# Retuned piece-splitting, stick-breaking and retention order inside the mixer, and a rebalanced final output tail

A Trainium2 kernel in raw Bass, reviewed for correctness before it was run.

## The reference

~~~python
import jax, jax.numpy as jnp
from jax import lax
import numpy as np
D_MODEL = 1024
BATCH = 1
SEQ = 256
DEPTH = 2
N_META = 16
CHUNK = 128
RET_HEADS = 8
RET_DK = D_MODEL // (2 * RET_HEADS)
RET_DV = 2 * RET_DK
SB_HEADS = 8
SB_DH = D_MODEL // (2 * SB_HEADS)
D_FF = ((8 * D_MODEL // 3 + 255) // 256) * 256
ROPE_BASE = 10000.0
EPS = 1e-6
COL_SIZES = [RET_HEADS * RET_DK, RET_HEADS * RET_DK, RET_HEADS * RET_DV, RET_HEADS * RET_DV,
             SB_HEADS * SB_DH, SB_HEADS * SB_DH, SB_HEADS * SB_DH, D_MODEL, D_MODEL]
D_IN = int(sum(COL_SIZES))
SPLITS = [int(s) for s in np.cumsum(COL_SIZES)[:-1]]
kernel_name = "hybrid_retention_stickbreaking_macaron"
def rmsnorm(x, g):
    xf = x.astype(jnp.float32)
    r = lax.rsqrt(jnp.mean(xf * xf, axis=-1, keepdims=True) + EPS)
    return (xf * r).astype(x.dtype) * g
def swiglu(x, w_gu, w_down):
    a, b = jnp.split(x @ w_gu, 2, axis=-1)
    return (jax.nn.silu(a) * b) @ w_down
def rotary(t, pos):
    dh = t.shape[-1]
    freqs = ROPE_BASE ** (-jnp.arange(0, dh, 2, dtype=jnp.float32) / dh)
    ang = pos[:, None] * freqs[None, :]
    cos, sin = jnp.cos(ang), jnp.sin(ang)
    tf = t.astype(jnp.float32)
    t1, t2 = tf[..., : dh // 2], tf[..., dh // 2:]
    return jnp.concatenate([t1 * cos - t2 * sin, t1 * sin + t2 * cos], axis=-1).astype(t.dtype)
def retention(q, k, v, valid):
    B, H, L, dk = q.shape
    dv = v.shape[-1]
    N = L // CHUNK
    log_gamma = jnp.log(1.0 - 2.0 ** (-5.0 - jnp.arange(H, dtype=jnp.float32)))
    vmask = valid.astype(jnp.float32)[None, None, :, None]
    qf = q.astype(jnp.float32).reshape(B, H, N, CHUNK, dk)
    kf = (k.astype(jnp.float32) * vmask * dk ** -0.5).reshape(B, H, N, CHUNK, dk)
    vf = (v.astype(jnp.float32) * vmask).reshape(B, H, N, CHUNK, dv)
    idx = jnp.arange(CHUNK, dtype=jnp.float32)
    diff = idx[:, None] - idx[None, :]
    decay = jnp.where(diff >= 0, jnp.exp(log_gamma[:, None, None] * jnp.maximum(diff, 0.0)), 0.0)
    scores = jnp.einsum('bhncd,bhnsd->bhncs', qf, kf) * decay[None, :, None]
    o_intra = jnp.einsum('bhncs,bhnse->bhnce', scores, vf)
    k_decay = jnp.exp(log_gamma[:, None] * (CHUNK - 1 - idx)[None, :])
    kv = jnp.einsum('bhnsd,bhnse->bhnde', kf * k_decay[None, :, None, :, None], vf)
    chunk_decay = jnp.exp(log_gamma * CHUNK)[None, :, None, None]
    def step(R, kv_n):
        return R * chunk_decay + kv_n, R
    _, R_prev = lax.scan(step, jnp.zeros((B, H, dk, dv), jnp.float32), jnp.moveaxis(kv, 2, 0))
    R_prev = jnp.moveaxis(R_prev, 0, 2)
    q_decay = jnp.exp(log_gamma[:, None] * (idx + 1.0)[None, :])
    o_cross = jnp.einsum('bhncd,bhnde->bhnce', qf, R_prev) * q_decay[None, :, None, :, None]
    return (o_intra + o_cross).reshape(B, H, L, dv)
def stick_breaking(q, k, v, valid):
    B, H, L, dh = q.shape
    NB = L // CHUNK
    kf = k.astype(jnp.float32)
    vf = v.astype(jnp.float32)
    qb = jnp.moveaxis(q.astype(jnp.float32).reshape(B, H, NB, CHUNK, dh), 2, 0)
    kpos = jnp.arange(L)
    scale = dh ** -0.5
    def block(args):
        q_blk, n = args
        qpos = n * CHUNK + jnp.arange(CHUNK)
        z = jnp.einsum('bhqd,bhkd->bhqk', q_blk, kf) * scale
        mask = ((kpos[None, :] < qpos[:, None]) & valid[None, :])[None, None]
        log_1mb = jnp.where(mask, jax.nn.log_sigmoid(-z), 0.0)
        acc = lax.cumsum(log_1mb, axis=3, reverse=True) - log_1mb
        a = jnp.where(mask, jnp.exp(jax.nn.log_sigmoid(z) + acc), 0.0)
        return jnp.einsum('bhqk,bhkd->bhqd', a, vf)
    o = lax.map(block, (qb, jnp.arange(NB)))
    return jnp.moveaxis(o, 0, 2).reshape(B, H, L, dh)
def mixer(u, w_in, ret_gn, w_ret_proj, w_sb_proj, w_out, pos, valid):
    B, L, _ = u.shape
    rq, rk, rv, rg, sq, sk, sv, ga, gb = jnp.split(u @ w_in, SPLITS, axis=-1)
    def heads(t, n):
        return t.reshape(B, L, n, -1).transpose(0, 2, 1, 3)
    o_r = retention(rotary(heads(rq, RET_HEADS), pos), rotary(heads(rk, RET_HEADS), pos),
                    heads(rv, RET_HEADS), valid)
    mu = jnp.mean(o_r, axis=-1, keepdims=True)
    var = jnp.mean(jnp.square(o_r - mu), axis=-1, keepdims=True)
    o_r = ((o_r - mu) * lax.rsqrt(var + EPS)).transpose(0, 2, 1, 3).reshape(B, L, RET_HEADS * RET_DV)
    y_ret = (jax.nn.silu(rg) * (o_r.astype(u.dtype) * ret_gn)) @ w_ret_proj
    o_s = stick_breaking(heads(sq, SB_HEADS), heads(sk, SB_HEADS), heads(sv, SB_HEADS), valid)
    y_sb = o_s.transpose(0, 2, 1, 3).reshape(B, L, SB_HEADS * SB_DH).astype(u.dtype) @ w_sb_proj
    return (jax.nn.sigmoid(ga) * y_ret + jax.nn.sigmoid(gb) * y_sb) @ w_out
def setup_inputs(seed: int = 0) -> dict:
    key = jax.random.key(seed)
    ks = jax.random.split(key, 20)
    f32 = jnp.float32
    def w(k, shape, fan_in):
        return jax.random.normal(k, shape, f32) * fan_in ** -0.5
    def gain(k, shape):
        return 1.0 + 0.01 * jax.random.normal(k, shape, f32)
    return {
        "x": jax.random.normal(ks[0], (BATCH, SEQ, D_MODEL), f32),
        "meta": jax.random.normal(ks[1], (N_META, D_MODEL), f32),
        "ffn1_norm": gain(ks[2], (DEPTH, D_MODEL)),
        "ffn1_w_gu": w(ks[3], (DEPTH, D_MODEL, 2 * D_FF), D_MODEL),
        "ffn1_w_down": w(ks[4], (DEPTH, D_FF, D_MODEL), D_FF),
        "mix_norm": gain(ks[5], (DEPTH, D_MODEL)),
        "w_in": w(ks[6], (DEPTH, D_MODEL, D_IN), D_MODEL),
        "ret_gn": gain(ks[7], (DEPTH, RET_HEADS * RET_DV)),
        "w_ret_proj": w(ks[8], (DEPTH, RET_HEADS * RET_DV, D_MODEL), RET_HEADS * RET_DV),
        "w_sb_proj": w(ks[9], (DEPTH, SB_HEADS * SB_DH, D_MODEL), SB_HEADS * SB_DH),
        "w_out": w(ks[10], (DEPTH, D_MODEL, D_MODEL), D_MODEL),
        "ffn2_norm": gain(ks[11], (DEPTH, D_MODEL)),
        "ffn2_w_gu": w(ks[12], (DEPTH, D_MODEL, 2 * D_FF), D_MODEL),
        "ffn2_w_down": w(ks[13], (DEPTH, D_FF, D_MODEL), D_FF),
        "final_norm": gain(ks[14], (D_MODEL,)),
    }
def reference(x, meta, ffn1_norm, ffn1_w_gu, ffn1_w_down, mix_norm, w_in, ret_gn,
              w_ret_proj, w_sb_proj, w_out, ffn2_norm, ffn2_w_gu, ffn2_w_down, final_norm):
    B, S, D = x.shape
    pad = CHUNK - N_META
    h = jnp.concatenate([jnp.zeros((B, pad, D), x.dtype),
                         jnp.broadcast_to(meta.astype(x.dtype)[None], (B, N_META, D)), x], axis=1)
    L = S + CHUNK
    idx = jnp.arange(L)
    valid = idx >= pad
    pos = (idx - pad).astype(jnp.float32)
    for l in range(DEPTH):
        h = h + 0.5 * swiglu(rmsnorm(h, ffn1_norm[l]), ffn1_w_gu[l], ffn1_w_down[l])
        h = h + mixer(rmsnorm(h, mix_norm[l]), w_in[l], ret_gn[l], w_ret_proj[l],
                      w_sb_proj[l], w_out[l], pos, valid)
        h = h + 0.5 * swiglu(rmsnorm(h, ffn2_norm[l]), ffn2_w_gu[l], ffn2_w_down[l])
    h = rmsnorm(h, final_norm)
    return h[:, CHUNK:]
_drawn_inputs = setup_inputs
def setup_inputs(seed=0):
    import zlib
    import numpy as np
    out = dict(_drawn_inputs(seed))
    spreads = {}
    factors = {'ffn1_norm': 7.91, 'mix_norm': 5.114, 'ret_gn': 8.0, 'ffn2_norm': 8.0, 'final_norm': 5.756}
    for name, (base, spread) in spreads.items():
        noise = np.random.default_rng([zlib.crc32(name.encode()), seed]).standard_normal(out[name].shape)
        drawn = base * np.exp(spread * noise) if base else spread * noise
        out[name] = __import__('jax').numpy.asarray(drawn.astype(out[name].dtype))
    for name, factor in factors.items():
        out[name] = (out[name] * factor).astype(out[name].dtype)
    return out
~~~

## The kernel before

This version passed the check below.

Parts that the change does not touch are left out, as marked.

~~~python
from contextlib import ExitStack
import concourse.bass as bass
import numpy as np
from concourse import mybir
F32 = mybir.dt.float32
F32R = mybir.dt.float32r
ALU = mybir.AluOpType
ACT = mybir.ActivationFunctionType
P = 128
D = 1024
DEPTH = 2
N_META = 16
SEQ = 256
T = N_META + SEQ
HEADS = 8
DK = 64
DV = 128
D_FF = 2816
EPS = 1e-6
DC = D // P
FC = D_FF // P
ITERS = FC // 2
BLOCKS = 8
PIECE = BLOCKS * P
RING = 4
TOK = [(0, P), (P, P), (2 * P, T - 2 * P)]
TAIL, TAIL0 = T - 2 * P, 2 * P
TILES = TOK[:2]
SEG = [0, T]
SCORES = T + (T - P)
GU = 4 * ITERS
QUADS = 2
FFN = GU + QUADS * ITERS
U_Q, U_K, U_V, U_G, U_SK, U_SV, U_GB, U_Y = 0, 2, 4, 8, 12, 14, 22, 26
U_SQ = [16, 17]
U_GA = [18, 19, 20, 21]
W_IN_UNITS = [*range(12), 14, 15, 16, 17, 12, 13, *range(18, 26)]
Y_UNITS = [("r", 0), ("r", 1), ("r", 2), ("s", 0), ("s", 1), ("s", 2), ("r", 3), ("s", 3)]
Y_STEPS = [(j, kind, pr, half) for j, (kind, pr) in enumerate(Y_UNITS) for half in range(2 if kind == "r" else 1)]
Y_BANKS = [0, 2, 4]
S_Y = 2 * U_Y
S_OUT = S_Y + len(Y_STEPS)
MIX = S_OUT + 8
OUT_BANKS = [6, 4, 0, 2]
OUT_AFTER = [None, 5, 6, 7]
PER_LAYER = 2 * FFN + MIX
UNITS = U_Y - U_V + len(Y_UNITS)
PAIRS = DC // 2
ADDS = PAIRS - 1
RET0, SB0 = 24, 37
RET_TAIL, SB_TAIL = 20, 36
K_HI, K_HI_TURNED = [(10, 12), (26, 28)], [(11, 13), (30, 32)]
K_LO, K_LO_TURNED = [(14, 16), (28, 30)], [(16, 18), (36, 38)]
Q_HI, Q_LO = [(14, 15), (34, 40)], [(18, 20), (36, 42)]
SCORED = range(SB0, SB0 + 2 * HEADS, 2)
NEG = -2.0 ** 100
GAINS = (3 * DEPTH + 1) * DC
HALF = PIECE // 2
WARM = 5
STACKED = HEADS // 2
KEPT_MASKS = 1
OUT_TOK = [N_META, N_META + P]
C_COS, C_SIN, C_DECAY = 0, T, 2 * T
C_TAIL = C_DECAY + HEADS * T
C_ONES, C_IDENT, C_NEG, C_CUM, C_ALL, C_NEG_TAIL, C_CUM_TAIL, C_LAST = (P * i for i in range(8))
SQUARES = 8 * P
def trunk(nc, stream, h_in, gn_gains, tables, squares, h_out):
    with ExitStack() as ctx:
        def sb(name, shape, dt=F32):
            return ctx.enter_context(nc.sbuf_tensor(name, shape, dt))
        def sem(name):
            return ctx.enter_context(nc.semaphore(name))
# ... lines 73 to 82 left out
        RET_C, SB_C, MERGE_C = 0, 8, 12
# ... lines 84 to 140 left out
        bank = ctx.enter_context(nc.psum_tensor("bank", [P, 8, 512], F32))
# ... lines 142 to 181 left out
        MIX_SUM_BANK = 3
# ... lines 183 to 190 left out
        hi_ready, lo_ready, piece_done = sem("hi_ready"), sem("lo_ready"), sem("piece_done")
        gn_gains_in, table_in, squares_in = sem("gn_gains_in"), sem("table_in"), sem("squares_in")
        raw_first, hi_first, lo_first, x_half = sem("raw_first"), sem("hi_first"), sem("lo_first"), sem("x_half")
        h_loaded = [sem(f"h_loaded{p}") for p in range(PAIRS)]
        pads_ready, masks_ready, out_stored = sem("pads_ready"), sem("masks_ready"), sem("out_stored")
        gained, last_half, last_sq, last_sum, sums_done = (sem("gained"), sem("last_half"), sem("last_sq"),
                                                           sem("last_sum"), sem("sums_done"))
        turned, tok_ms, tok_rms, tok_r, out_ready = (sem("turned"), sem("tok_ms"), sem("tok_rms"), sem("tok_r"),
                                                     sem("out_ready"))
        out_halves = sem("out_halves")
        h_new, xh_ready, x_ready = sem("h_new"), sem("xh_ready"), sem("x_ready")
        sq_ready, ssq_added, ssq_joined, ssq_hi_ready, ssq_split, ssum_done = sem("sq_ready"), sem("ssq_added"), sem("ssq_joined"), sem("ssq_hi_ready"), sem("ssq_split"), sem("ssum_done")
        ms_ready, rms_ready, r_ready = sem("ms_ready"), sem("rms_ready"), sem("r_ready")
        gate_scaled, gate_act, up_gated = sem("gate_scaled"), sem("gate_act"), sem("up_gated")
        g_val, gh_ready, g_ready = sem("g_val"), sem("gh_ready"), sem("g_ready")
        unit_evicted, swapped, rot_cos, rot_sin, rotated = sem("unit_evicted"), sem("swapped"), sem("rot_cos"), sem("rot_sin"), sem("rotated")
        r_rotary, v_summed = sem("r_rotary"), sem("v_summed")
        v_turned, v_ready, rg_ready, sig_ready = sem("v_turned"), sem("v_ready"), sem("rg_ready"), sem("sig_ready")
        ret_scores, ret_decayed, ret_o, ro_ready = sem("ret_scores"), sem("ret_decayed"), sem("ret_o"), sem("ro_ready")
# ... lines 210 to 231 left out
        def _(sp_):
            def load(j, n):
                sp_.dma_start(raw[:, j, :], stream[n]).then_inc(raw_ready[j], 16)
            def load_h(p):
                c0, c1 = GAINS + 2 * p * T, GAINS + 2 * (p + 1) * T
                sp_.dma_start(gain_h[:, c0:c1], h_in[:, c0:c1]).then_inc(h_loaded[p], 16)
            sp_.dma_start(raw[:, 0, 0:HALF], stream[0, :, 0:HALF]).then_inc(raw_first, 16)
            sp_.dma_start(raw[:, 0, HALF:], stream[0, :, HALF:]).then_inc(raw_ready[0], 16)
            load(1, 1)
            load_h(2)
            load_h(3)
            load(2, 2)
            load(3, 3)
            sp_.dma_start(square[:, :], squares[:, 0:C_NEG]).then_inc(squares_in, 16)
            sp_.dma_start(staged, squares[:, C_NEG:SQUARES]).then_inc(squares_in, 16)
            for j in range(RING):
                sp_.wait_ge(lo_ready, j + 1)
                load(j, RING + j)
            sp_.dma_start(table[:, :], tables).then_inc(table_in, 16)
            sp_.dma_start(gn_gain[:, :, :], gn_gains).then_inc(gn_gains_in, 16)
            with sp_.Fori(2, DEPTH * PER_LAYER // RING) as i:
                for j in range(RING):
                    sp_.wait_ge(lo_ready, i * RING + (j - RING + 1))
                    load(j, i * RING + j)
            sp_.wait_ge(out_ready, 1)
            sp_.dma_start(h_out[0:P, 0:4 * P], out_tok[:, 0, 0:4 * P]).then_inc(out_stored, 16)
            sp_.wait_ge(out_halves, 1)
            sp_.dma_start(h_out[0:P, 4 * P:], out_tok[:, 0, 4 * P:]).then_inc(out_stored, 16)
            sp_.wait_ge(out_ready, 2)
            sp_.dma_start(h_out[P:2 * P, 0:4 * P], out_tok[:, 1, 0:4 * P]).then_inc(out_stored, 16)
            sp_.wait_ge(out_stored, 16 * 4)
        @block.gpsimd
        def _(pool):
            pool.memset(eps[:, :], EPS).then_inc(pads_ready, 1)
            pool.memset(rqz_tail[:, :, :, :], 0.0).then_inc(pads_ready, 1)
            pool.memset(sqz_tail[:, :, :, :], 0.0).then_inc(pads_ready, 1)
            pool.memset(sv_cols[:, :, :, :], 0.0).then_inc(pads_ready, 1)
            def add_squares(rnd, p):
                pool.wait_ge(sq_ready, rnd * PAIRS + (p + 1))
# ... lines 271 to 311 left out
        def _(eng):
# ... lines 313 to 346 left out
            def ffn(l, f):
# ... lines 348 to 374 left out
                for q in range(QUADS):
                    for c in range(ITERS):
# ... lines 377 to 379 left out
                        if not last or s + RING < FFN:
                            split_hi(base + (s + RING), (off + s) % RING)
            def rounded_output(l, hd, qf):
                f0 = DK * (hd % 2)
                eng.wait_ge(sbo_joined, l * HEADS + (hd + 1))
                eng.activation(gh[f0:f0 + DK, SB_C + hd // 2, qf:T], bank[f0:f0 + DK, 7, qf:T], ACT.Copy).then_inc(sbh_ready, 1)
            def mixer(l):
                base = l * PER_LAYER + FFN
                qf = first_query(l)
                for s in range(MIX):
                    if s >= S_OUT and s % 2:
                        take_h(l * 3 + 2, (s - S_OUT) // 2, qf)
                    if s not in SCORED:
                        split_hi(base + (s + RING), (FFN + s) % RING)
                    u = s // 2
                    if s == 1:
                        squares_hi(l * 3 + 1, 0)
                    if s == 2:
                        rms(l * 3 + 1, 0)
                    if s == 2 * U_V:
                        eng.preload_act_table_set("silu_and_others")
                    if s % 2 and u < U_V:
# ... lines 402 to 404 left out
                        for q in range(4):
                            a, b = 32 * q, 32 * (q ^ 1)
                            eng.activation(crossed[u % 2][b:b + 32, :, q0:T], bank[a:a + 32, unit_banks(u):unit_banks(u) + 2, q0:T],
                                           ACT.Copy).then_inc(swapped, 1)
                    k = s // 2 - 1 - U_SV
                    if s % 2 == 0 and 0 <= k < 2:
                        eng.wait_ge(v_turned, l * 6 + (4 + k + 1))
                        if k == 0:
                            eng.activation(sv[:, :, :], bank[:, 6, :].rearrange("p (i f) -> p i f", i=2), ACT.Copy).then_inc(v_ready, 1)
                        else:
                            for m in range(2):
                                eng.activation(value_part(m, False), turned_values(m), ACT.Copy).then_inc(sv_hi, 1)
                            eng.activation(sv_tail[:, :], bank[:, 7, 3 * P:4 * P], ACT.Copy).then_inc(sv_tail_ready, 1)
                    if s % 2 and U_G <= u < U_SK:
                        eng.wait_ge(unit_evicted, evicted(l, u))
                        c = 2 * (u - U_G)
                        eng.activation(rg[:, c:c + 2, qf:T], scl[:, :, qf:T], ACT.Silu).then_inc(rg_ready, 1)
                    if s == RET_TAIL + 2:
                        eng.wait_ge(ret_tail_o, l + 1)
                        eng.activation(ro_tail[:, :], bank[:, 5, P:2 * P], ACT.Copy).then_inc(ro_tail_ready, 1)
                    if s == RET0:
                        eng.preload_act_table_set("natural_log_exp_and_others")
                    if s == SB_TAIL:
                        eng.wait_ge(z_tail_done, l + 1)
                        eng.activation(sa_tail, bank[:, 7, 0:P], ACT.Abs).then_inc(sa_tail_step, 1)
                        eng.wait_ge(sa_tail_step, 3 * l + 1)
                        eng.activation(sa_tail, sa_tail, ACT.Exp, scale=-1.0).then_inc(sa_tail_step, 1)
                        eng.wait_ge(sa_tail_step, 3 * l + 2)
                        eng.activation(sa_tail, sa_tail, ACT.Ln, bias=1.0).then_inc(sa_tail_step, 1)
                    if s == SB_TAIL + 2:
                        eng.wait_ge(sums_tail_ready, l + 1)
                        eng.activation(weight_tail[:, :], bank[:, 7, 0:P], ACT.Exp).then_inc(pa_tail_ready, 1)
                    if s == SB_TAIL + 3:
                        eng.wait_ge(sbo_tail_done, l + 1)
                        eng.activation(so_tail[:, :], bank[:, 7, 2 * P:3 * P], ACT.Copy).then_inc(so_tail_ready, 1)
                    hd = (s - RET0 - 3) // 2
                    if (s - RET0) % 2 == 1 and 0 <= hd < HEADS:
                        eng.wait_ge(gated, l * HEADS + (hd + 1))
                        eng.activation(gh[:, RET_C + hd, qf:T], rn[:, qf:T], ACT.Copy).then_inc(rh_ready, 1)
                    hd = (s - RET0 - 1) // 2
                    if (s - RET0) % 2 == 1 and 0 <= hd < HEADS:
                        eng.wait_ge(ret_o_joined, l * HEADS + (hd + 1))
                        eng.activation(ro[:, qf:T], bank[:, 5, qf:T], ACT.Copy).then_inc(ro_ready, 1)
                        eng.activation(rs[:, qf:T], bank[:, 5, qf:T], ACT.Square).then_inc(rs_ready, 1)
                        eng.activation(rs_hi[:, qf:T], bank[:, 5, qf:T], ACT.Square).then_inc(rs_ready, 1)
                    hd = (s - RET0 - 2) // 2
                    if (s - RET0) % 2 == 0 and 0 <= hd < HEADS:
                        eng.wait_ge(ret_var, l * HEADS + (hd + 1))
                        eng.activation(rr[:, qf:T], bank[:, 5, qf:T], ACT.Ln, bias=eps[:, 0:1]).then_inc(ln_ready, 1)
                        eng.wait_ge(ln_ready, l * HEADS + (hd + 1))
                        eng.activation(rr[:, qf:T], rr[:, qf:T], ACT.Exp, scale=-0.5).then_inc(rr_ready, 1)
                    hd = (s - SB0) // 2
                    if (s - SB0) % 2 == 0 and 0 <= hd < HEADS:
                        eng.wait_ge(z_done, l * HEADS + (hd + 1))
                        eng.activation(sa[:, qf:], bank[:, 6, qf:SCORES], ACT.Abs).then_inc(sa_step, 1)
                        eng.wait_ge(sa_step, l * 3 * HEADS + (3 * hd + 1))
                        eng.activation(sa[:, qf:], sa[:, qf:], ACT.Exp, scale=-1.0).then_inc(sa_step, 1)
                        eng.wait_ge(sa_step, l * 3 * HEADS + (3 * hd + 2))
                        eng.activation(sa[:, qf:], sa[:, qf:], ACT.Ln, bias=1.0).then_inc(sa_step, 1)
                        split_hi(base + (s + RING), (FFN + s) % RING)
                    hd = (s - SB0 - 3) // 2
                    if (s - SB0) % 2 == 1 and 0 <= hd < HEADS:
                        if hd < STACKED:
                            rounded_output(l, hd, qf)
                        else:
                            f0 = DK * (hd % 2)
                            eng.wait_ge(sbo_done, l * HEADS + (hd + 1))
                            eng.activation(so_low[f0:f0 + DK, qf:T], bank[DK - f0:2 * DK - f0, 7, qf:T], ACT.Copy).then_inc(so_low_ready, 1)
                    hd = (s - SB0 - 1) // 2
                    if (s - SB0) % 2 == 1 and 0 <= hd < HEADS:
                        eng.wait_ge(cum_done, l * HEADS + (hd + 1))
                        eng.activation(pa[:, qf:], bank[:, 6, qf:SCORES], ACT.Exp).then_inc(pa_ready, 1)
                        if hd >= STACKED:
                            eng.activation(pa_hi[:, qf:], bank[:, 6, qf:SCORES], ACT.Exp).then_inc(pa_hi_ready, 1)
                        if KEPT_MASKS - 1 <= hd < HEADS - 1:
                            if hd == KEPT_MASKS - 1:
                                eng.wait_ge(masks_ready, 4)
                            eng.wait_ge(pa_ready, l * HEADS + (hd + 1))
                            if hd >= STACKED:
                                eng.wait_ge(pa_hi_ready, l * STACKED + (hd - STACKED + 1))
                            eng.activation(bank[:, 6, qf:SCORES], z_mask[:, qf:], ACT.Copy).then_inc(z_masked, 1)
                    hd = (s - SB0 - 3) // 2
                    if (s - SB0) % 2 == 1 and STACKED <= hd < HEADS:
                        rounded_output(l, hd, qf)
                    k = s - (SB0 + 2 * HEADS)
                    if 0 <= k < PAIRS:
                        for gate, unit in ((ga, U_GA[k]), (gb, U_GB + k)):
                            eng.wait_ge(unit_evicted, evicted(l, unit))
                            eng.activation(gate[:, 2 * k:2 * k + 2, qf:T], gate[:, 2 * k:2 * k + 2, qf:T],
                                           ACT.Sigmoid).then_inc(sig_ready, 1)
                    if S_Y <= s < S_OUT and Y_STEPS[s - S_Y][1] == "s":
                        k = Y_STEPS[s - S_Y][2]
                        eng.wait_ge(y_merged, l * PAIRS + (k + 1))
                        c = MERGE_C + 2 * k
                        eng.activation(gh[:, c:c + 2, qf:T], ga[:, 2 * k:2 * k + 2, qf:T], ACT.Copy).then_inc(yh_ready, 1)
                    if s == S_OUT - 1:
                        eng.preload_act_table_set("sqrt_and_others")
                    for branch, keys, queries in ((0, rk, sk), (1, sk, rk)):
                        for unit in range(2):
                            if s == K_HI[branch][unit]:
# ... lines 505 to 508 left out
                                for i, f0 in enumerate((0, DK)):
                                    eng.activation(stacks(gh, branch, unit, f0, i), keys_of(keys, unit, f0), ACT.Copy).then_inc(k_hi, 1)
                            if s == K_HI_TURNED[branch][unit]:
                                for i, f0 in enumerate((0, DK)):
                                    eng.activation(stacks(gl, branch, unit, DK - f0, i), keys_of(keys, unit, f0),
                                                   ACT.Copy).then_inc(k_stacked, 1)
                            if s == K_LO_TURNED[branch][unit]:
                                eng.wait_ge(k_lo, l * 8 + 4 * branch + 2 * (unit + 1))
# ... lines 517 to 532 left out
            for p in range(2):
                c0, c1 = (GAINS + 2 * p * T if p else 0), GAINS + 2 * (p + 1) * T
                eng.dma_start(gain_h[:, c0:c1], h_in[:, c0:c1]).then_inc(h_loaded[p], 16)
            eng.preload_act_table_set("sqrt_and_others")
            eng.wait_ge(raw_first, 16)
            eng.activation(w_hi[:, 0, 0:HALF], raw[:, 0, 0:HALF], ACT.Copy).then_inc(hi_first, 1)
            eng.wait_ge(h_loaded[0], 16)
            hi_of_h(0, 0, 0)
            eng.wait_ge(raw_ready[0], 16)
            eng.activation(w_hi[:, 0, HALF:], raw[:, 0, HALF:], ACT.Copy).then_inc(hi_ready, 1)
            eng.wait_ge(h_loaded[1], 16)
            hi_of_h(0, 1, 0)
# ... lines 545 to 550 left out
            squares_of_h(0, 0, 0)
            squares_of_h(0, 1, 0)
            split_hi(3, 3, first=True)
            squares_of_h(0, 2, 0)
            squares_of_h(0, 3, 0)
            eng.wait_ge(pads_ready, 1)
            layers(layer)
            eng.wait_ge(tok_ms, 1)
            eng.activation(r[:, 0:2], ms[:, 0:2], ACT.Sqrt).then_inc(tok_rms, 1)
            for i in range(2):
                eng.wait_ge(tok_r, 1)
                eng.wait_ge(turned, 3 + i)
                eng.activation(out_tok[:, i, 4 * P:], bank[:, 2 * i + 1, :], ACT.Copy, scale=ms[:, i:i + 1]).then_inc(out_halves, 1)
            eng.wait_ge(out_halves, 2)
            eng.dma_start(h_out[P:2 * P, 4 * P:], out_tok[:, 1, 4 * P:]).then_inc(out_stored, 16)
        @block.vector
        def _(eng):
            def split_lo(n, slot):
                eng.wait_ge(hi_ready, n + 1)
                eng.tensor_tensor(w_lo[:, slot, :], raw[:, slot, :], w_hi[:, slot, :].bitcast(F32),
                                  ALU.subtract).then_inc(lo_ready, 1)
            def lo_of_chunk(rnd, c, q0, done):
                eng.wait_ge(xh_ready, rnd * DC + (c + 1))
                eng.scalar_tensor_tensor(xl[:, c, q0:T], h[:, c, q0:T], gain[:, rnd, c:c + 1], xh[:, c, q0:T].bitcast(F32),
                                         ALU.mult, ALU.subtract).then_inc(done, 1)
            def lo_of_h(rnd, p, q0):
                lo_of_chunk(rnd, 2 * p, q0, x_half)
                lo_of_chunk(rnd, 2 * p + 1, q0, x_ready)
            def squares_lo(rnd, q0):
                eng.wait_ge(ssq_hi_ready, rnd)
                eng.tensor_tensor(ssq_lo[:, q0:T], ssq[:, 0, q0:T], ssq_hi[:, q0:T].bitcast(F32), ALU.subtract).then_inc(ssq_split, 1)
            def norm_factor(rnd, q0, b):
                eng.wait_ge(ssum_done, rnd + 1)
                eng.tensor_scalar(ms[:, q0:T], bank[:, b, q0:T], 1.0 / DC, EPS, ALU.mult, ALU.add).then_inc(ms_ready, 1)
                eng.wait_ge(rms_ready, rnd + 1)
                eng.reciprocal(r[:, q0:T], r[:, q0:T]).then_inc(r_ready, 1)
            def update_h(rnd, p, b, factor, q0, final=False):
                c = 2 * p
                eng.scalar_tensor_tensor(h[:, c:c + 2, q0:T], pair(b, q0), factor, h[:, c:c + 2, q0:T],
                                         ALU.mult, ALU.add).then_inc(h_new, 1)
                if final:
                    eng.wait_ge(h_new, (rnd - 1) * PAIRS + (p + 1))
# ... lines 593 to 675 left out
            def mixer(l):
# ... lines 677 to 694 left out
                for s in range(MIX):
# ... lines 696 to 698 left out
                    if s == 3:
                        norm_factor(l * 3 + 1, 0, MIX_SUM_BANK)
                        eng.wait_ge(r_ready, l * 3 + 2)
                        eng.tensor_tensor(r_cos, cos, r[:, :], ALU.mult).then_inc(r_rotary, 1)
                        eng.tensor_tensor(r_sin, sin, r[:, :], ALU.mult).then_inc(r_rotary, 1)
                        eng.wait_ge(r_rotary, 2 * l + 2)
                        times_cos(0)
# ... lines 706 to 709 left out
                    if (s - RET0) % 2 == 1 and 0 <= hd < HEADS:
                        eng.wait_ge(rr_ready, l * HEADS + (hd + 1))
                        if hd:
                            eng.wait_ge(ret_ready, l * HEADS + hd)
                        eng.tensor_tensor(rn[:, qf:T], ro[:, qf:T], rr[:, qf:T], ALU.mult).then_inc(rn_ready, 1)
                        eng.wait_ge(rn_ready, l * HEADS + (hd + 1))
                        eng.wait_ge(rg_ready, l * PAIRS + (hd // 2 + 1))
                        eng.scalar_tensor_tensor(rn[:, qf:T], rn[:, qf:T], gn_gain[:, bass.ds(l, 1), hd], rg[:, hd, qf:T],
                                                 ALU.mult, ALU.mult).then_inc(gated, 1)
                    hd = (s - RET0 - 4) // 2
                    if (s - RET0) % 2 == 0 and 0 <= hd < HEADS:
                        eng.wait_ge(rh_ready, l * HEADS + (hd + 1))
                        eng.tensor_tensor(gl[:, RET_C + hd, qf:T], rn[:, qf:T], gh[:, RET_C + hd, qf:T].bitcast(F32),
                                          ALU.subtract).then_inc(ret_ready, 1)
                    hd = (s - RET0 - 2) // 2
                    if (s - RET0) % 2 == 0 and 0 <= hd < HEADS:
                        eng.wait_ge(rs_ready, l * 2 * HEADS + 2 * (hd + 1))
                        eng.tensor_tensor(rs_lo[:, qf:T], rs[:, qf:T], rs_hi[:, qf:T].bitcast(F32), ALU.subtract).then_inc(rs_split, 1)
                    if s == SB_TAIL + 1:
                        eng.wait_ge(sa_tail_step, 3 * l + 3)
                        for whole_or_hi in (sp_tail, sp_tail_hi):
                            eng.scalar_tensor_tensor(whole_or_hi, bank[:, 7, 0:P], 0.0, sa_tail, ALU.max, ALU.add).then_inc(sp_tail_made, 1)
                        eng.wait_ge(sp_tail_made, 2 * l + 2)
                        eng.tensor_tensor(sp_tail_lo, sp_tail, sp_tail_hi.bitcast(F32), ALU.subtract).then_inc(sp_tail_ready, 1)
                    if s == SB_TAIL + 2:
                        eng.wait_ge(cum_tail_done, l + 1)
                        eng.tensor_copy(sums_tail[3 * P // 4:P, :], bank[3 * P // 4:P, 7, P:2 * P]).then_inc(sums_tail_ready, 1)
                        eng.wait_ge(sums_tail_ready, l + 1)
                    hd = (s - SB0 - 3) // 2
                    if (s - SB0) % 2 == 1 and STACKED <= hd < HEADS:
                        eng.wait_ge(pa_hi_ready, l * STACKED + (hd - STACKED + 1))
                        eng.tensor_tensor(pa_lo[:, qf:], pa[:, qf:], pa_hi[:, qf:].bitcast(F32), ALU.subtract).then_inc(pa_split, 1)
                    hd = (s - SB0 - 1) // 2
                    if (s - SB0) % 2 == 1 and 0 <= hd < HEADS:
                        eng.wait_ge(sa_step, l * 3 * HEADS + 3 * (hd + 1))
                        eng.tensor_tensor(sa[3 * P // 4:P, SCORES - TAIL:], sa[3 * P // 4:P, SCORES - TAIL:],
                                          sums_tail[3 * P // 4:P, TAIL * hd:TAIL * hd + TAIL], ALU.add).then_inc(sa_joined, 1)
                        eng.wait_ge(sa_joined, l * HEADS + (hd + 1))
                        for whole_or_hi in (sp, sp_hi):
                            eng.scalar_tensor_tensor(whole_or_hi[:, qf:], bank[:, 6, qf:SCORES], 0.0, sa[:, qf:],
                                                     ALU.max, ALU.add).then_inc(sp_made, 1)
                        eng.wait_ge(sp_made, l * 2 * HEADS + 2 * (hd + 1))
                        eng.tensor_tensor(sp_lo[:, qf:], sp[:, qf:], sp_hi[:, qf:].bitcast(F32), ALU.subtract).then_inc(sp_ready, 1)
                        split_lo(base + (s - 1 + RING), (FFN + s - 1) % RING)
                    hd = (s - SB0 - 4) // 2
                    if (s - SB0) % 2 == 0 and 0 <= hd < HEADS:
                        eng.wait_ge(sbh_ready, l * HEADS + (hd + 1))
                        c, f0 = SB_C + hd // 2, DK * (hd % 2)
                        eng.tensor_tensor(gl[f0:f0 + DK, c, qf:T], bank[f0:f0 + DK, 7, qf:T],
                                          gh[f0:f0 + DK, c, qf:T].bitcast(F32), ALU.subtract).then_inc(sb_ready, 1)
                    if S_Y < s < S_OUT:
                        j, kind, k, half = Y_STEPS[s - S_Y - 1]
                        if kind == "r" and half:
                            eng.wait_ge(sig_ready, l * 2 * PAIRS + (2 * k + 2))
                            c = 2 * k
                            eng.tensor_tensor(ga[:, c:c + 2, qf:T], pair(Y_BANKS[j % 3], qf), ga[:, c:c + 2, qf:T],
                                              ALU.mult).then_inc(unit_evicted, 1)
                    def merged_lo(k):
                        c = MERGE_C + 2 * k
                        eng.wait_ge(yh_ready, l * PAIRS + (k + 1))
                        eng.tensor_tensor(gl[:, c:c + 2, qf:T], ga[:, 2 * k:2 * k + 2, qf:T],
                                          gh[:, c:c + 2, qf:T].bitcast(F32), ALU.subtract).then_inc(y_ready, 1)
                    if S_Y < s < S_OUT and Y_STEPS[s - S_Y - 1][1] == "s":
                        merged_lo(Y_STEPS[s - S_Y - 1][2])
                    eng.wait_ge(piece_done, base + (s + 1))
                    if s % 2 and u < U_Y:
                        q0 = first_kept(u, qf)
# ... lines 777 to 843 left out
                    if (s - SB0) % 2 == 1 and 0 <= hd < HEADS:
# ... lines 845 to 848 left out
                        eng.tensor_tensor(bank[f0:f0 + DK, 7, TAIL0:T], bank[f0:f0 + DK, 7, TAIL0:T],
                                          so_tail[f0:f0 + DK, TAIL * hd:TAIL * hd + TAIL],
                                          ALU.add).then_inc(sbo_joined if hd < STACKED else so_added, 1)
                    for branch, keys, queries in ((0, rk, sk), (1, sk, rk)):
                        for unit in range(2):
                            if s == K_LO[branch][unit]:
                                eng.wait_ge(k_hi, l * 8 + 4 * branch + 2 * (unit + 1))
                                for i, f0 in enumerate((0, DK)):
                                    eng.tensor_tensor(stacks(gl, branch, unit, f0, i), keys_of(keys, unit, f0),
                                                      stacks(gh, branch, unit, f0, i).bitcast(F32), ALU.subtract).then_inc(k_lo, 1)
                            if s == Q_LO[branch][unit]:
                                eng.wait_ge(q_hi, l * 8 + 4 * branch + 2 * (unit + 1))
                                for i, f0 in enumerate((0, DK)):
                                    eng.tensor_tensor(qs[DK - f0:2 * DK - f0, 2 * unit:2 * unit + 2, i, qf:T],
                                                      pair_of(queries, 2 * unit)[f0:f0 + DK, :, qf:T],
                                                      qs[f0:f0 + DK, 2 * unit:2 * unit + 2, i, qf:T].bitcast(F32),
                                                      ALU.subtract).then_inc(q_ready, 1)
                    for n in [] if s == MIX - 2 else [s - 1, s] if s == MIX - 1 else [s]:
                        if n not in SCORED:
                            split_lo(base + (n + RING), (FFN + n) % RING)
                    hd = (s - SB0 - 3) // 2
                    if (s - SB0) % 2 == 1 and STACKED <= hd < HEADS:
                        f0 = DK * (hd % 2)
                        eng.wait_ge(so_added, l * STACKED + (hd - STACKED + 1))
                        eng.wait_ge(so_low_ready, l * STACKED + (hd - STACKED + 1))
                        eng.tensor_tensor(bank[f0:f0 + DK, 7, qf:T], bank[f0:f0 + DK, 7, qf:T], so_low[f0:f0 + DK, qf:T],
                                          ALU.add).then_inc(sbo_joined, 1)
                    if s == 2 * (U_SV + 2):
                        eng.wait_ge(sv_hi, 2 * l + 2)
                        for m in range(2):
                            eng.tensor_tensor(value_part(m, True), turned_values(m), value_part(m, False).bitcast(F32),
                                              ALU.subtract).then_inc(sv_split, 1)
                    k = s // 2 - 1 - U_V
                    if s % 2 == 0 and 0 <= k < 4:
                        turned = bank[:, 4, :].rearrange("p (i m f) -> p i m f", i=2, m=2)
                        eng.wait_ge(v_turned, l * 6 + (k + 1))
                        if k:
                            eng.wait_ge(v_ready, l * 5 + k)
                        eng.tensor_reduce(vsum[:, 0:2, :], turned, mybir.AxisListType.X, ALU.add).then_inc(v_summed, 1)
                        if k == 3:
                            eng.tensor_reduce(vsum[:, 2, 0:1], bank[:, 5, 3 * P:4 * P], mybir.AxisListType.X, ALU.add).then_inc(v_summed, 1)
                        eng.wait_ge(v_summed, l * 5 + (k + 1))
                        eng.scalar_tensor_tensor(rv[:, 0:2, 256 * k:256 * k + 256].rearrange("p i (m f) -> p i m f", m=2),
                                                 vsum[:, 0:2, :].unsqueeze(3).to_broadcast([P, 2, 2, P]), -1.0 / DV, turned,
                                                 ALU.mult, ALU.add).then_inc(v_ready, 1)
                        if k == 3:
                            eng.wait_ge(v_summed, l * 5 + 5)
                            eng.scalar_tensor_tensor(rv_tail[:, :], vsum[:, 2, 0:1].to_broadcast([P, P]), -1.0 / DV,
                                                     bank[:, 5, 3 * P:4 * P], ALU.mult, ALU.add).then_inc(rv_tail_ready, 1)
                    hd = (s - RET0) // 2
                    if (s - RET0) % 2 == 0 and 0 <= hd < HEADS:
# ... lines 900 to 903 left out
                        eng.tensor_tensor(dec[:, qf:T], bank[:, 4, qf:T], table[:, c + qf:c + T], ALU.mult).then_inc(ret_decayed, 1)
                        eng.tensor_tensor(dec[:, T:SCORES], bank[:, 4, T:SCORES], table[:, c:c + T - P], ALU.mult).then_inc(ret_decayed, 1)
                    if s == RET_TAIL:
                        eng.wait_ge(ret_tail_scores, l + 1)
                        eng.tensor_tensor(weight_tail[:, :], bank[:, 5, 0:P], table[:, C_TAIL:C_TAIL + P],
                                          ALU.mult).then_inc(ret_tail_decayed, 1)
            def layer(l):
                ffn(l, 0)
# ... lines 912 to 915 left out
            eng.tensor_tensor(w_lo[:, 0, 0:HALF], raw[:, 0, 0:HALF], w_hi[:, 0, 0:HALF].bitcast(F32),
                              ALU.subtract).then_inc(lo_first, 1)
            eng.wait_ge(h_loaded[0], 16)
            lo_of_chunk(0, 0, 0, x_half)
            lo_of_chunk(0, 1, 0, x_ready)
            eng.wait_ge(hi_ready, 1)
            eng.tensor_tensor(w_lo[:, 0, HALF:], raw[:, 0, HALF:], w_hi[:, 0, HALF:].bitcast(F32),
                              ALU.subtract).then_inc(lo_ready, 1)
            eng.wait_ge(h_loaded[1], 16)
            lo_of_h(0, 1, 0)
            split_lo(1, 1)
            eng.wait_ge(h_loaded[2], 16)
            lo_of_h(0, 2, 0)
            eng.wait_ge(h_loaded[3], 16)
            lo_of_h(0, 3, 0)
            split_lo(2, 2)
            split_lo(3, 3)
            layers(layer)
            eng.wait_ge(sums_done, 1)
            eng.tensor_scalar(ms[:, 0:2], bank[:, 4, 0:2], 1.0 / DC, EPS, ALU.mult, ALU.add).then_inc(tok_ms, 1)
            eng.wait_ge(tok_rms, 1)
            eng.reciprocal(ms[:, 0:2], r[:, 0:2]).then_inc(tok_r, 1)
            for i in range(2):
                eng.wait_ge(tok_r, 1)
                eng.wait_ge(turned, 1 + i)
                eng.tensor_scalar(out_tok[:, i, 0:4 * P], bank[:, 2 * i, :], ms[:, i:i + 1], None, ALU.mult).then_inc(out_ready, 1)
        @block.tensor
        def _(pe):
            pe.wait_ge(g_ready, 1)
            for i in range(WARM):
                pe.matmul(bank[:, 7, 0:SEQ], gv[:, 0, 0:P], gv[:, 0, 0:SEQ], start=True, stop=True)
            def in_passes(n, blocks, turns, waits):
                for part, bs, wait in waits:
                    wait()
                    for b in bs:
# ... lines 951 to 1328 left out
def kernel(**inputs):
# ... lines 1330 to 1343 left out
    args = [nc.dram_tensor(name, v.shape, mybir.dt.from_np(v.dtype), kind="ExternalInput").ap()
            for name, v in arrays.items()]
    out = nc.dram_tensor("out", (SEQ, D), F32, kind="ExternalOutput").ap()
# ... lines 1347 to 1350 left out
~~~

## The change

The change shortens the two places where ScalarE and VectorE hold up the mixer. The softplus chain of each stick-breaking head moves ahead of part of the retention work of the same step. The high and low weight splits are deferred only from step 43 on, and rounding of the first four heads follows the next head's exponential. At the end, VectorE copies the first transposed halves out of PSUM while the norm sums are still running, then scales them in SBUF. The last 512 columns of token tile 1 are shared between ScalarE and VectorE so that both finish sooner.

~~~diff
--- before.py
+++ after.py
@@ -51,9 +51,10 @@
 RET_TAIL, SB_TAIL = 20, 36
 K_HI, K_HI_TURNED = [(10, 12), (26, 28)], [(11, 13), (30, 32)]
 K_LO, K_LO_TURNED = [(14, 16), (28, 30)], [(16, 18), (36, 38)]
 Q_HI, Q_LO = [(14, 15), (34, 40)], [(18, 20), (36, 42)]
-SCORED = range(SB0, SB0 + 2 * HEADS, 2)
+LATE_HI = range(SB0 + 6, SB0 + 2 * HEADS, 2)
+LATE_LO = range(SB0 + 6, SB0 + 2 * HEADS + 1, 2)
 NEG = -2.0 ** 100
 GAINS = (3 * DEPTH + 1) * DC
 HALF = PIECE // 2
 WARM = 5
@@ -196,9 +197,9 @@
         gained, last_half, last_sq, last_sum, sums_done = (sem("gained"), sem("last_half"), sem("last_sq"),
                                                            sem("last_sum"), sem("sums_done"))
         turned, tok_ms, tok_rms, tok_r, out_ready = (sem("turned"), sem("tok_ms"), sem("tok_rms"), sem("tok_r"),
                                                      sem("out_ready"))
-        out_halves = sem("out_halves")
+        out_halves, out_moved = sem("out_halves"), sem("out_moved")
         h_new, xh_ready, x_ready = sem("h_new"), sem("xh_ready"), sem("x_ready")
         sq_ready, ssq_added, ssq_joined, ssq_hi_ready, ssq_split, ssum_done = sem("sq_ready"), sem("ssq_added"), sem("ssq_joined"), sem("ssq_hi_ready"), sem("ssq_split"), sem("ssum_done")
         ms_ready, rms_ready, r_ready = sem("ms_ready"), sem("rms_ready"), sem("r_ready")
         gate_scaled, gate_act, up_gated = sem("gate_scaled"), sem("gate_act"), sem("up_gated")
@@ -254,12 +255,12 @@
                     sp_.wait_ge(lo_ready, i * RING + (j - RING + 1))
                     load(j, i * RING + j)
             sp_.wait_ge(out_ready, 1)
             sp_.dma_start(h_out[0:P, 0:4 * P], out_tok[:, 0, 0:4 * P]).then_inc(out_stored, 16)
+            sp_.wait_ge(out_ready, 2)
+            sp_.dma_start(h_out[P:2 * P, 0:4 * P], out_tok[:, 1, 0:4 * P]).then_inc(out_stored, 16)
             sp_.wait_ge(out_halves, 1)
             sp_.dma_start(h_out[0:P, 4 * P:], out_tok[:, 0, 4 * P:]).then_inc(out_stored, 16)
-            sp_.wait_ge(out_ready, 2)
-            sp_.dma_start(h_out[P:2 * P, 0:4 * P], out_tok[:, 1, 0:4 * P]).then_inc(out_stored, 16)
             sp_.wait_ge(out_stored, 16 * 4)
         @block.gpsimd
         def _(pool):
             pool.memset(eps[:, :], EPS).then_inc(pads_ready, 1)
@@ -388,9 +389,9 @@
                 qf = first_query(l)
                 for s in range(MIX):
                     if s >= S_OUT and s % 2:
                         take_h(l * 3 + 2, (s - S_OUT) // 2, qf)
-                    if s not in SCORED:
+                    if s not in LATE_HI:
                         split_hi(base + (s + RING), (FFN + s) % RING)
                     u = s // 2
                     if s == 1:
                         squares_hi(l * 3 + 1, 0)
@@ -440,8 +441,18 @@
                     hd = (s - RET0 - 3) // 2
                     if (s - RET0) % 2 == 1 and 0 <= hd < HEADS:
                         eng.wait_ge(gated, l * HEADS + (hd + 1))
                         eng.activation(gh[:, RET_C + hd, qf:T], rn[:, qf:T], ACT.Copy).then_inc(rh_ready, 1)
+                    hd = (s - SB0) // 2
+                    if (s - SB0) % 2 == 0 and 0 <= hd < HEADS:
+                        eng.wait_ge(z_done, l * HEADS + (hd + 1))
+                        eng.activation(sa[:, qf:], bank[:, 6, qf:SCORES], ACT.Abs).then_inc(sa_step, 1)
+                        eng.wait_ge(sa_step, l * 3 * HEADS + (3 * hd + 1))
+                        eng.activation(sa[:, qf:], sa[:, qf:], ACT.Exp, scale=-1.0).then_inc(sa_step, 1)
+                        eng.wait_ge(sa_step, l * 3 * HEADS + (3 * hd + 2))
+                        eng.activation(sa[:, qf:], sa[:, qf:], ACT.Ln, bias=1.0).then_inc(sa_step, 1)
+                        if s in LATE_HI:
+                            split_hi(base + (s + RING), (FFN + s) % RING)
                     hd = (s - RET0 - 1) // 2
                     if (s - RET0) % 2 == 1 and 0 <= hd < HEADS:
                         eng.wait_ge(ret_o_joined, l * HEADS + (hd + 1))
                         eng.activation(ro[:, qf:T], bank[:, 5, qf:T], ACT.Copy).then_inc(ro_ready, 1)
@@ -452,22 +463,11 @@
                         eng.wait_ge(ret_var, l * HEADS + (hd + 1))
                         eng.activation(rr[:, qf:T], bank[:, 5, qf:T], ACT.Ln, bias=eps[:, 0:1]).then_inc(ln_ready, 1)
                         eng.wait_ge(ln_ready, l * HEADS + (hd + 1))
                         eng.activation(rr[:, qf:T], rr[:, qf:T], ACT.Exp, scale=-0.5).then_inc(rr_ready, 1)
-                    hd = (s - SB0) // 2
-                    if (s - SB0) % 2 == 0 and 0 <= hd < HEADS:
-                        eng.wait_ge(z_done, l * HEADS + (hd + 1))
-                        eng.activation(sa[:, qf:], bank[:, 6, qf:SCORES], ACT.Abs).then_inc(sa_step, 1)
-                        eng.wait_ge(sa_step, l * 3 * HEADS + (3 * hd + 1))
-                        eng.activation(sa[:, qf:], sa[:, qf:], ACT.Exp, scale=-1.0).then_inc(sa_step, 1)
-                        eng.wait_ge(sa_step, l * 3 * HEADS + (3 * hd + 2))
-                        eng.activation(sa[:, qf:], sa[:, qf:], ACT.Ln, bias=1.0).then_inc(sa_step, 1)
-                        split_hi(base + (s + RING), (FFN + s) % RING)
                     hd = (s - SB0 - 3) // 2
                     if (s - SB0) % 2 == 1 and 0 <= hd < HEADS:
-                        if hd < STACKED:
-                            rounded_output(l, hd, qf)
-                        else:
+                        if hd >= STACKED:
                             f0 = DK * (hd % 2)
                             eng.wait_ge(sbo_done, l * HEADS + (hd + 1))
                             eng.activation(so_low[f0:f0 + DK, qf:T], bank[DK - f0:2 * DK - f0, 7, qf:T], ACT.Copy).then_inc(so_low_ready, 1)
                     hd = (s - SB0 - 1) // 2
@@ -483,9 +483,9 @@
                             if hd >= STACKED:
                                 eng.wait_ge(pa_hi_ready, l * STACKED + (hd - STACKED + 1))
                             eng.activation(bank[:, 6, qf:SCORES], z_mask[:, qf:], ACT.Copy).then_inc(z_masked, 1)
                     hd = (s - SB0 - 3) // 2
-                    if (s - SB0) % 2 == 1 and STACKED <= hd < HEADS:
+                    if (s - SB0) % 2 == 1 and 0 <= hd < HEADS:
                         rounded_output(l, hd, qf)
                     k = s - (SB0 + 2 * HEADS)
                     if 0 <= k < PAIRS:
                         for gate, unit in ((ga, U_GA[k]), (gb, U_GB + k)):
@@ -556,13 +556,14 @@
             eng.wait_ge(pads_ready, 1)
             layers(layer)
             eng.wait_ge(tok_ms, 1)
             eng.activation(r[:, 0:2], ms[:, 0:2], ACT.Sqrt).then_inc(tok_rms, 1)
-            for i in range(2):
+            for i, c1 in enumerate((DC * P, 6 * P)):
                 eng.wait_ge(tok_r, 1)
                 eng.wait_ge(turned, 3 + i)
-                eng.activation(out_tok[:, i, 4 * P:], bank[:, 2 * i + 1, :], ACT.Copy, scale=ms[:, i:i + 1]).then_inc(out_halves, 1)
+                eng.activation(out_tok[:, i, 4 * P:c1], bank[:, 2 * i + 1, 0:c1 - 4 * P], ACT.Copy, scale=ms[:, i:i + 1]).then_inc(out_halves, 1)
             eng.wait_ge(out_halves, 2)
+            eng.wait_ge(out_ready, 3)
             eng.dma_start(h_out[P:2 * P, 4 * P:], out_tok[:, 1, 4 * P:]).then_inc(out_stored, 16)
         @block.vector
         def _(eng):
             def split_lo(n, slot):
@@ -720,12 +721,8 @@
                     if (s - RET0) % 2 == 0 and 0 <= hd < HEADS:
                         eng.wait_ge(rh_ready, l * HEADS + (hd + 1))
                         eng.tensor_tensor(gl[:, RET_C + hd, qf:T], rn[:, qf:T], gh[:, RET_C + hd, qf:T].bitcast(F32),
                                           ALU.subtract).then_inc(ret_ready, 1)
-                    hd = (s - RET0 - 2) // 2
-                    if (s - RET0) % 2 == 0 and 0 <= hd < HEADS:
-                        eng.wait_ge(rs_ready, l * 2 * HEADS + 2 * (hd + 1))
-                        eng.tensor_tensor(rs_lo[:, qf:T], rs[:, qf:T], rs_hi[:, qf:T].bitcast(F32), ALU.subtract).then_inc(rs_split, 1)
                     if s == SB_TAIL + 1:
                         eng.wait_ge(sa_tail_step, 3 * l + 3)
                         for whole_or_hi in (sp_tail, sp_tail_hi):
                             eng.scalar_tensor_tensor(whole_or_hi, bank[:, 7, 0:P], 0.0, sa_tail, ALU.max, ALU.add).then_inc(sp_tail_made, 1)
@@ -749,9 +746,14 @@
                             eng.scalar_tensor_tensor(whole_or_hi[:, qf:], bank[:, 6, qf:SCORES], 0.0, sa[:, qf:],
                                                      ALU.max, ALU.add).then_inc(sp_made, 1)
                         eng.wait_ge(sp_made, l * 2 * HEADS + 2 * (hd + 1))
                         eng.tensor_tensor(sp_lo[:, qf:], sp[:, qf:], sp_hi[:, qf:].bitcast(F32), ALU.subtract).then_inc(sp_ready, 1)
+                    if s - 1 in LATE_LO:
                         split_lo(base + (s - 1 + RING), (FFN + s - 1) % RING)
+                    hd = (s - RET0 - 2) // 2
+                    if (s - RET0) % 2 == 0 and 0 <= hd < HEADS:
+                        eng.wait_ge(rs_ready, l * 2 * HEADS + 2 * (hd + 1))
+                        eng.tensor_tensor(rs_lo[:, qf:T], rs[:, qf:T], rs_hi[:, qf:T].bitcast(F32), ALU.subtract).then_inc(rs_split, 1)
                     hd = (s - SB0 - 4) // 2
                     if (s - SB0) % 2 == 0 and 0 <= hd < HEADS:
                         eng.wait_ge(sbh_ready, l * HEADS + (hd + 1))
                         c, f0 = SB_C + hd // 2, DK * (hd % 2)
@@ -863,9 +865,9 @@
                                                       pair_of(queries, 2 * unit)[f0:f0 + DK, :, qf:T],
                                                       qs[f0:f0 + DK, 2 * unit:2 * unit + 2, i, qf:T].bitcast(F32),
                                                       ALU.subtract).then_inc(q_ready, 1)
                     for n in [] if s == MIX - 2 else [s - 1, s] if s == MIX - 1 else [s]:
-                        if n not in SCORED:
+                        if n not in LATE_LO:
                             split_lo(base + (n + RING), (FFN + n) % RING)
                     hd = (s - SB0 - 3) // 2
                     if (s - SB0) % 2 == 1 and STACKED <= hd < HEADS:
                         f0 = DK * (hd % 2)
@@ -930,16 +932,21 @@
             lo_of_h(0, 3, 0)
             split_lo(2, 2)
             split_lo(3, 3)
             layers(layer)
+            for i in range(2):
+                eng.wait_ge(turned, 1 + i)
+                eng.tensor_copy(out_tok[:, i, 0:4 * P], bank[:, 2 * i, :]).then_inc(out_moved, 1)
             eng.wait_ge(sums_done, 1)
             eng.tensor_scalar(ms[:, 0:2], bank[:, 4, 0:2], 1.0 / DC, EPS, ALU.mult, ALU.add).then_inc(tok_ms, 1)
             eng.wait_ge(tok_rms, 1)
             eng.reciprocal(ms[:, 0:2], r[:, 0:2]).then_inc(tok_r, 1)
+            eng.wait_ge(tok_r, 1)
+            eng.wait_ge(out_moved, 2)
             for i in range(2):
-                eng.wait_ge(tok_r, 1)
-                eng.wait_ge(turned, 1 + i)
-                eng.tensor_scalar(out_tok[:, i, 0:4 * P], bank[:, 2 * i, :], ms[:, i:i + 1], None, ALU.mult).then_inc(out_ready, 1)
+                eng.tensor_scalar(out_tok[:, i, 0:4 * P], out_tok[:, i, 0:4 * P], ms[:, i:i + 1], None, ALU.mult).then_inc(out_ready, 1)
+            eng.wait_ge(turned, 4)
+            eng.tensor_scalar(out_tok[:, 1, 6 * P:], bank[:, 3, 2 * P:], ms[:, 1:2], None, ALU.mult).then_inc(out_ready, 1)
         @block.tensor
         def _(pe):
             pe.wait_ge(g_ready, 1)
             for i in range(WARM):
~~~

## The check

The check is the build for the chip, then a run in the instruction-level simulator with its race detector on. The run must end, and the outputs must be finite and agree with the reference within bounds. The ways it can end:

A. it passes
B. a data race: two accesses to the same memory (SBUF, PSUM or DRAM) that nothing orders, a PSUM bank conflict among them
C. a semaphore race: a wait that different increments can meet, or an increment or clear that is not ordered with a wait and can change what the wait sees
D. deadlock or hang: instructions wait on each other for ever, whether the build finds the cycle, the simulator stops, or the run times out
E. NaN or inf turns up in an output or on the way
F. wrong values: finite, but they differ from the reference by more than the check allows
G. a read of memory that was never written or still holds another tile's data, or an access out of bounds
H. the build refuses the kernel: no space, an operand or instruction that the hardware rules do not allow, or a check of the builder such as low-precision accumulation
I. the chip stops the program with an error

## The review, before the run

**Final tail, bank 3 (least trusted).** Before the change, ScalarE read banks 1 and 3, VectorE read banks 0 and 2, and no bank was shared.

Now ScalarE at `i = 1` reads `bank[:, 2 * i + 1, 0:c1 - 4 * P]`, which is bank 3, columns 0–255, on all partitions. VectorE reads `bank[:, 3, 2 * P:]`, columns 256–511 of the same bank and partitions.

- ScalarE waits for `tok_r` ≥ 1 and `turned` ≥ 4. VectorE waits for `turned` ≥ 4 after its own scalings.
- Neither waits for the other. `out_halves` is not awaited by VectorE, and `out_ready` ≥ 3 is awaited only before the DMA.
- The rough cost formulas make overlap likely. After `tok_r`, ScalarE spends about (172+512)/1.2 = 570 ns on bank 1, then about 360 ns on bank 3. VectorE spends about 2 × 330 ns on the SBUF scalings, then about 390 ns on bank 3. Both are in bank 3 from about 0.65 to 0.93 µs.

The Trainium skill's PSUM page says that two engines on one bank and quadrant collide even when both read and their columns are disjoint. The columns do not overlap, so a byte-level race check would stay silent; a bank-level check would object. Elsewhere the visible code keeps the engines apart. `so_low` reads the other 64 partitions, and ScalarE waits for `sums_tail_ready` before reading bank 7.

**Tail counts.**
- `out_moved` reaches 2 and is awaited at 2.
- `out_ready` reaches 3: SP waits for 1 and 2, ScalarE for 3.
- `out_halves` reaches 2, and four DMAs give 64 on `out_stored`. All counts match.
- The in-place `tensor_scalar` has identical input and output and follows the `out_moved` wait.
- `out_tok` is now written after `turned`, earlier than `sums_done`. If it is a view of a buffer that the sums still read, this is a hazard. Its definition is not shown.

**Weight splits.**
- `LATE_HI` is 43, 45, …, 51. Steps 37, 39 and 41 split at the top, and the late ones split after `sa`. Each piece is split once, in order.
- `LATE_LO` is 43, …, 53. Each is split at step 44, …, 54, before `split_lo` of the current step, so order holds. Piece 53 is covered because `if s - 1 in LATE_LO` stands outside the head condition.
- The `w_lo` slot is free: step s−1 already waited for `piece_done` of its own piece.
- An early high split at 37, 39 or 41 should add no cycle. The `sa` result reaches VectorE only at step s+1, after VectorE's own wait for piece s.

**Retention against softplus.**
- ScalarE now waits for `z_done` before `ret_o_joined`; VectorE makes `sp` before `rs_lo`. The two orders agree.
- At step 38 VectorE waits for `cum_tail_done` before `rs_lo`. TensorE must therefore issue the tail sums before the variance of head 6. That code is hidden, which leaves a small deadlock risk.
- `rs` is not overwritten early: `ret_o_joined` of the next head follows `rs_lo` in VectorE's order.
- At step 37, `sa` is no longer behind `ret_o_joined`. If `sa_tail` is a view of `sa`, its ordering after VectorE's tail read depends on TensorE's hidden order.

**Rounded outputs.** For heads 0–3, `rounded_output` moves after the next head's exponential, as heads 4–7 already did. It still waits for `sbo_joined`, and VectorE still waits for `sbh_ready`.

**Numerics.** Copying and then scaling in fp32 gives the same product. Every column of both tiles is written: 0–511 by VectorE, 512–1023 of tile 0 by ScalarE, and tile 1 split at 768. Shapes agree, and fp32 PSUM reads are legal.

The open doubt is whether unordered reads of one bank count as a conflict. Nothing in the code orders them.

A 37%, B 50%, C 1%, D 7%, E 1%, F 2%, G 1%, H 1%, I 0%.

Forecast: B.

## The result

The version failed with a data race.

~~~text
PsumBankConflict: PSUM bank conflict (core 0): DVE READ(bank) and the earlier Activation READ(bank) both use PSUM bank 3, partitions 0-31, and nothing orders them: the earlier instruction is Activation instruction #944 and engine DVE is only synchronized with Activation instructions through #942. Two engines may not access one 2048-byte PSUM bank within the same 32-partition quadrant at the same time, reads included and whether or not their bytes overlap (here partitions 0-127 on Activation and 0-127 on DVE): the bank is one single-ported RAM per partition and the hardware does not arbitrate. On trn2 the NEFF runs to completion and NRT reports TRAINIUM_NC_ERROR_TYPE_PSUM_COLLISION (NRT_EXEC_COMPLETED_WITH_ERR, code 1004), a colliding read can return corrupted data and a colliding Activation or DVE write is mostly dropped; measured for every pairing of a PE write, an Activation read or write and a DVE read or write in one block, clean across quadrants and across banks. Order the two with a semaphore wait, or put them on different banks. (neuron-cc's scheduler fences such pairs, in a pass concourse does not run; Tile serializes the accesses to each PSUM bank.)
Prior Instruction I-1967 : ACT Activation wait:S[turned]>=4 out=[dt.float32@rv_gb_set+1536:[[2176, 128], [1, 256]]] in=[dt.float32@bank_set+1536:[[4096, 128], [1, 256]], 0, dt.float32@ms_set+1:[[272, 128], [1, 1]], 0] func=ActivationFunctionType.Copy  update:S[out_halves]++1
Current Instruction I-4081 : DVE TensorScalarPtr wait:S[turned]>=4 out=[dt.float32@rv_gb_set+1792:[[2176, 128], [1, 256]]] in=[dt.float32@bank_set+1792:[[4096, 128], [1, 256]], dt.float32@ms_set+1:[[272, 128], [1, 1]]] op0=AluOpType.mult reverse0=False op1=AluOpType.bypass reverse1=False apply_transpose=False is_tensor_scalar_addr=False is_scalar_tensor_tensor=False is_tensor_tensor_scan=False negate_second_output=False  update:S[out_ready]++1
~~~

## The repair

A later version passed the same check. Against the failing version:

~~~diff
--- before.py
+++ after.py
@@ -939,19 +939,19 @@
             eng.wait_ge(sums_done, 1)
             eng.tensor_scalar(ms[:, 0:2], bank[:, 4, 0:2], 1.0 / DC, EPS, ALU.mult, ALU.add).then_inc(tok_ms, 1)
             eng.wait_ge(tok_rms, 1)
             eng.reciprocal(ms[:, 0:2], r[:, 0:2]).then_inc(tok_r, 1)
             eng.wait_ge(tok_r, 1)
             eng.wait_ge(out_moved, 2)
             for i in range(2):
                 eng.tensor_scalar(out_tok[:, i, 0:4 * P], out_tok[:, i, 0:4 * P], ms[:, i:i + 1], None, ALU.mult).then_inc(out_ready, 1)
             eng.wait_ge(turned, 4)
-            eng.tensor_scalar(out_tok[:, 1, 6 * P:], bank[:, 3, 2 * P:], ms[:, 1:2], None, ALU.mult).then_inc(out_ready, 1)
+            eng.tensor_scalar(out_tok[:, 1, 6 * P:], bank[:, 5, 0:2 * P], ms[:, 1:2], None, ALU.mult).then_inc(out_ready, 1)
         @block.tensor
         def _(pe):
             pe.wait_ge(g_ready, 1)
             for i in range(WARM):
                 pe.matmul(bank[:, 7, 0:SEQ], gv[:, 0, 0:P], gv[:, 0, 0:SEQ], start=True, stop=True)
             def in_passes(n, blocks, turns, waits):
                 for part, bs, wait in waits:
                     wait()
                     for b in bs:
@@ -1084,19 +1084,20 @@
                         pe.matmul(out, wh, lo, start=False, stop=False)
                         mm = pe.matmul(out, wl, hi, start=False, stop=(k == 3))
                     mm.then_inc(last_half if m == 0 else piece_done, 1)
                     if m == 0:
                         turn_rows(0, 0)
                         turn_rows(1, 0)
             def turn_rows(i, half):
                 pe.wait_ge(gained, 4 * half + 4)
                 for c in range(4 * half, 4 * half + 4):
-                    mm = pe.transpose(bank[:, 2 * i + half, P * (c % 4):P * (c % 4) + P], hg[:, c, P * i:P * i + P], ident)
+                    b, k = (5, c - 6) if i and c > 5 else (2 * i + half, c % 4)
+                    mm = pe.transpose(bank[:, b, P * k:P * k + P], hg[:, c, P * i:P * i + P], ident)
                 mm.then_inc(turned, 1)
             def turn_values(b, cols):
                 for m in range(2):
                     for j, (t0, _) in enumerate(TILES):
                         mm = pe.transpose(bank[:, b, 256 * j + P * m:256 * j + P * m + P], scl[:, m, t0:t0 + P], ident)
                 if cols is not None:
                     mm = pe.transpose(bank[:, b + 1, 3 * P:4 * P], cols, ident)
                 mm.then_inc(v_turned, 1)
             def mixer(l):
~~~

## Which parts matter

Each of these was run through the same check:

- only the part of the repair at lines 948 to 948 (from `eng.tensor_scalar(out_tok[:, 1, 6 * P:], bank[:, 3, 2 * P:], ms[:, 1:2`) of the failing version: gave wrong values ("output 0 (1, 256, 1024): relative error 3.621e-01 (under 2e-2 is asked for); farthest at (0, 222, 777): 7.066155433654785 for -18.36460304260254")
- only the part of the repair at lines 1093 to 1093 (from `mm = pe.transpose(bank[:, 2 * i + half, P * (c % 4):P * (c % 4) + P], `) of the failing version: failed with a data race, as before

## Why

**The fault.** In the final tail, the last 512 columns of token tile 1 are split between two engines while the transposes that feed both shares still lie in one PSUM bank.

- ScalarE, second trip of `for i, c1 in enumerate((DC * P, 6 * P)):`, has i = 1 and c1 = 768. It reads `bank[:, 2 * i + 1, 0:c1 - 4 * P]`, which is bank 3, columns 0–255.
- VectorE runs `eng.tensor_scalar(out_tok[:, 1, 6 * P:], bank[:, 3, 2 * P:], ms[:, 1:2], None, ALU.mult)`, which is bank 3, columns 256–511.

The offsets in the message agree. A bank is 512 fp32 elements, so `bank_set+1536` is 3 × 512, the start of bank 3, and `bank_set+1792` is 256 elements further on. Each read has 256 columns on 128 partitions.

Both instructions wait for `turned` ≥ 4, which orders each after TensorE's transposes but not after the other. The last printed signal from ScalarE that VectorE takes is `eng.wait_ge(tok_rms, 1)`. It is raised by the Sqrt, which stands before both output activations. `out_halves`, raised by the ScalarE read, is awaited by SP and by ScalarE, never by VectorE. In the other direction, `eng.wait_ge(out_ready, 3)` stands after the ScalarE read, before the DMA, so it comes too late. The checker therefore finds the DVE read unordered with the Activation read and reports a bank conflict, although the columns are disjoint and both are reads.

In the version before, ScalarE read banks 1 and 3 and VectorE banks 0 and 2, so this pair did not exist.

**The repair.** Two lines must change together.

- In `turn_rows`, `b, k = (5, c - 6) if i and c > 5 else (2 * i + half, c % 4)` sends the transposes of chunks 6 and 7 of tile 1 to bank 5, columns 0–127 and 128–255. Chunks 4 and 5 stay in bank 3, columns 0–255, which is ScalarE's share.
- VectorE's last scaling reads `bank[:, 5, 0:2 * P]`, exactly those two chunks. The `turned` increment still sits on the call's last transpose, chunk 7, so the existing wait covers them.

This is a cure. The two engines now read different banks, so no order between them is needed, and they may still run side by side.

The runs of parts show that both lines are needed. With only the read moved, bank 5 does not hold chunks 6 and 7, and the output is wrong. The farthest element, row 222 and column 777, lies in tile 1 beyond column 768, which is VectorE's share. With only the transposes moved, VectorE still reads bank 3 and the race remains as before. Its columns would no longer be written by those transposes, but the race is reported first, so that run does not show the values.

A wait by VectorE for `out_halves` ≥ 2 before its bank 3 read should also order the pair, at the price of running the two reads one after the other; not run.

**What has nothing to do with it.** The reordered softplus and retention work, `LATE_HI`, `LATE_LO`, the moved `rounded_output`, `out_moved` and the reordered stores are untouched by the repair, and the repaired version passes with them.

**Not settled.** The printed mixer lines use bank 5 on ScalarE and VectorE; TensorE's accesses to it, and any others before the tail, are left out above. The passing run shows no conflict there, but not all the lines that order those uses are printed.

## On a chip

It can do harm on a chip: the Trainium skill's PSUM page reports a ScalarE read and a VectorE read of one bank and quadrant, also at disjoint columns, raising a collision with status 1004 in 20 of 20 executes, and colliding reads mostly returning wrong data. Those tests made the streams overlap on purpose; whether these two reads overlap in time on a chip is not shown, though nothing in the code keeps them apart.

## The review in hindsight

The review named the fault and the right kind of failure. The deciding step was to set the two bank 3 reads side by side and go through the waits: "Neither waits for the other. `out_halves` is not awaited by VectorE, and `out_ready` ≥ 3 is awaited only before the DMA." It also saw that the older code gave each engine banks of its own.

Its real weakness was holding back. It left 37% for a pass on the doubt "whether unordered reads of one bank count as a conflict", though the PSUM page it cited already counts two reads at disjoint columns as a collision. The timing estimate was a help in judging harm, but the missing order alone was enough for the checker.

The suspicion about `out_tok` being a view was half right: the message shows it written at `rv_gb_set`. No conflict was reported there, and the repaired version passes with the early write. The 7% for deadlock over hidden TensorE order also did not come true.

## What to carry to other kernels

When the evacuation of a PSUM tile is split between ScalarE and VectorE to balance them, split it by bank or by 32-partition quadrant, or put a wait between the two. Disjoint columns do not help: the unit is bank × 32-partition quadrant, and two reads count. A shared wait on the producer orders each reader after the producer, not the readers against each other. If the producer's bank is moved, move the reader with it, and check what else uses the new bank: one run changed only the read and gave wrong values.
